# A change to a kernel

A Trainium2 kernel in Tile. Each change is traced through the code before it is run; then its result is given, and at the end why.

## The inputs

From the reference program:

~~~python
D_MODEL = 2048
BATCH = 1
SEQ = 256
DEPTH = 2
N_HEADS = 16
HEAD_DIM = 128
N_KV_HEADS = 4
Q_GROUP = N_HEADS // N_KV_HEADS
ATT_WIDTH = N_HEADS * HEAD_DIM
KV_WIDTH = N_KV_HEADS * HEAD_DIM
MOBA_BLOCK = 256
MOBA_TOPK = 3
Q_CHUNK = 128
SWA_WINDOW = 128
SWA_BLOCK = 128
NUM_BUCKETS = 32
MAX_DISTANCE = 128
D_FF = 5504
CONV_WIDTH = 3
N_A_LAYERS = DEPTH // 2
N_B_LAYERS = DEPTH - N_A_LAYERS
ALPHA = (2.0 * DEPTH) ** 0.25
BETA = (8.0 * DEPTH) ** -0.25
LN_EPS = 1e-5
NEG = -1e30
kernel_name = "yoco_moba_swa_convffn_deepnorm"
_drawn_inputs = setup_inputs
def setup_inputs(seed: int = 0) -> dict:
    key = jax.random.key(seed)
    ks = jax.random.split(key, 16)
    f32 = jnp.float32
    nrm = lambda k, shape, s: jax.random.normal(k, shape, f32) * s
    x = nrm(ks[0], (BATCH, SEQ, D_MODEL), 1.0)
    rel_bias = nrm(ks[1], (NUM_BUCKETS, N_HEADS), 0.5)
    qkv_scale = jnp.concatenate([jnp.ones((2 * ATT_WIDTH,), f32), jnp.full((ATT_WIDTH,), BETA, f32)])
    moba_w_qkv = nrm(ks[2], (N_A_LAYERS, D_MODEL, 3 * ATT_WIDTH), D_MODEL ** -0.5) * qkv_scale
    moba_w_o = nrm(ks[3], (N_A_LAYERS, ATT_WIDTH, D_MODEL), BETA * ATT_WIDTH ** -0.5)
    kv_scale = jnp.concatenate([jnp.ones((KV_WIDTH,), f32), jnp.full((KV_WIDTH,), BETA, f32)])
    swa_w_kv = nrm(ks[4], (D_MODEL, 2 * KV_WIDTH), D_MODEL ** -0.5) * kv_scale
    swa_w_q = nrm(ks[5], (N_B_LAYERS, D_MODEL, ATT_WIDTH), D_MODEL ** -0.5)
    swa_sinks = nrm(ks[6], (N_B_LAYERS, N_HEADS), 1.0)
    swa_w_o = nrm(ks[7], (N_B_LAYERS, ATT_WIDTH, D_MODEL), BETA * ATT_WIDTH ** -0.5)
    ffn_w_up = nrm(ks[8], (DEPTH, D_MODEL, 2 * D_FF), D_MODEL ** -0.5)
    ffn_conv_w = nrm(ks[9], (DEPTH, CONV_WIDTH, 2 * D_FF), CONV_WIDTH ** -0.5)
    ffn_conv_b = nrm(ks[10], (DEPTH, 2 * D_FF), 0.01)
    ffn_w_down = nrm(ks[11], (DEPTH, D_FF, D_MODEL), BETA * D_FF ** -0.5)
    ln_g = 1.0 + nrm(ks[12], (DEPTH, 2, D_MODEL), 0.02)
    ln_b = nrm(ks[13], (DEPTH, 2, D_MODEL), 0.02)
    return {"x": x, "rel_bias": rel_bias, "moba_w_qkv": moba_w_qkv, "moba_w_o": moba_w_o,
            "swa_w_kv": swa_w_kv, "swa_w_q": swa_w_q, "swa_sinks": swa_sinks, "swa_w_o": swa_w_o,
            "ffn_w_up": ffn_w_up, "ffn_conv_w": ffn_conv_w, "ffn_conv_b": ffn_conv_b,
            "ffn_w_down": ffn_w_down, "ln_g": ln_g, "ln_b": ln_b}
def setup_inputs(seed=0):
    import zlib
    import numpy as np
    out = dict(_drawn_inputs(seed))
    spreads = {}
    factors = {'swa_sinks': 25.728, 'ffn_conv_b': 8.0, 'rel_bias': 2.822, 'swa_w_q': 2.747}
    for name, (base, spread) in spreads.items():
        noise = np.random.default_rng([zlib.crc32(name.encode()), seed]).standard_normal(out[name].shape)
        drawn = base * np.exp(spread * noise) if base else spread * noise
        out[name] = __import__('jax').numpy.asarray(drawn.astype(out[name].dtype))
    for name, factor in factors.items():
        out[name] = (out[name] * factor).astype(out[name].dtype)
    return out
~~~

## The kernel

This version passes the check below. Parts that the changes do not touch are left out, as marked.

~~~python
import math
from contextlib import ExitStack
import numpy as np
import concourse.bass as bass
import concourse.tile as tile
from concourse import mybir
from concourse.masks import make_identity
from concourse._compat import with_exitstack
F32 = mybir.dt.float32
F32R = mybir.dt.float32r
AF = mybir.ActivationFunctionType
ALU = mybir.AluOpType
AX = mybir.AxisListType
P = 128
T = 256
D = 2048
KB = D // P
NH = 16
KVH = 4
GRP = NH // KVH
DFF = 5504
FT = DFF // P
NCH = D // 512
NBUCKET = 32
MAXD = 128
SWA = 128
ALPHA = math.sqrt(2.0)
EPS = 1e-5
NEG = -1e30
SCALE = P ** -0.5
UL = 384
RAW_BUFS = 4
HALF_BUFS = 4
AHEAD = HALF_BUFS - 1
HW = 1024
SPARE = 4
WARM = 18
COLS = 2 * (((0, 4), (4, 8), (8, 12), (12, 16)),)
# ... lines 39 to 46 stand in the diff
    stat = ctx.enter_context(tc.tile_pool(name="stat", bufs=4))
    big = ctx.enter_context(tc.tile_pool(name="big", bufs=1))
    wpool = ctx.enter_context(tc.tile_pool(name="wpool", bufs=RAW_BUFS))
    spool = ctx.enter_context(tc.tile_pool(name="spool", bufs=HALF_BUFS))
# ... lines 51 to 68 stand in the diff
    def home(tile, j):
        return [tile[:, k:k + 2, :].rearrange("p a b -> p (a b)") for k in (4 * j, 4 * j + 2)]
    def high_upto(i, behind=None):
        while todo["high"] <= min(i, n_halves - 1):
            s = todo["high"]
            if s in aside:
                wh, wl = home(*aside.pop(s))
            else:
                wh = spool.tile([P, HW], F32R, name="wh")
                wl = spool.tile([P, HW], F32R, name="wl")
            halves[s] = placed[s] = (wh, wl)
            for j, c in enumerate(pieces(s)):
                nc.scalar.activation(wh[:, c], raws[s][:, c], AF.Copy)
                if len(pieces(s)) > 1:
                    low_piece(s, c)
                if behind:
                    behind(j)
            todo["high"] += 1
    def low_piece(s, c):
        wh, wl = placed[s]
        nc.vector.tensor_tensor(out=wl[:, c], in0=raws[s][:, c], in1=wh[:, c].bitcast(F32), op=ALU.subtract)
    def split_upto(i, behind=None):
        while todo["low"] <= min(i, n_halves - 1):
            s = todo["low"]
# ... lines 93 to 101 stand in the diff
        fs = before.setdefault(slot["now"] + n, [])
        fs.insert(0 if first else len(fs), (f, a))
    def pe_at(n, f, *a):
        behind.setdefault(slot["now"] + n, []).append((f, a))
    def run(agenda):
        for n in sorted(n for n in agenda if n <= slot["now"]):
            for f, a in agenda.pop(n):
                f(*a)
    def step():
        run(behind)
        slot["now"] += 1
    nexth = {"i": 0}
    def take(ahead=AHEAD):
        i = nexth["i"]
        nexth["i"] += 1
        if i in reach:
            run(before)
        split_upto(max(i + ahead, reach.get(i, 0)))
        run(before)
        return halves.pop(i)
    xT = big.tile([P, KB, 2 * T], F32R, name="xT")
    res = big.tile([P, 2, D], F32, name="res")
# ... lines 124 to 155 stand in the diff
    for _ in range(WARM):
        nc.tensor.transpose(warm[:, 0:P], ident, ident)
    eps = const.tile([P, 1], F32, name="eps")
    nc.vector.memset(eps, EPS)
    sk = const.tile([P, NH], F32, name="sk")
    nsk = const.tile([P, NH], F32, name="nsk")
    junk = const.tile([P, 1], F32, name="junk")
    ud = dram.tile([2, NH, UL], F32, name="ud")
    band = dram.tile([2, NH, P, 2 * P], F32, name="band")
    def bias_table(pool):
        rb = pool.tile([NBUCKET, NH], F32, name="rb", bufs=1)
        oh = pool.tile([NBUCKET, UL], F32, name="oh", bufs=1)
        us = pool.tile([NH, 2, UL], F32, name="us", bufs=1)
        nc.sync.dma_start(rb, relb)
        nc.sync.dma_start(oh, onehot)
        nc.sync.dma_start(us, umask)
        nc.sync.dma_start(sk, bass.AP(tensor=sinks.tensor, offset=sinks.offset, ap=[[0, P], [1, NH]]))
        def table():
            pu = psum.tile([P, 512], F32, name="at")
            nc.tensor.matmul(pu[:NH, :UL], rb, oh, start=True, stop=True)
            for l in range(2):
# ... lines 177 to 188 stand in the diff
        o = acc[:, 0:T]
        for hf in range(2):
            wh, wl = take()
            for j in range(8):
                k = hf * 8 + j
                nc.tensor.matmul(acc, cols(wh, j), xT[:, k, :], start=(k == 0), stop=False)
            for j in range(8):
                k = hf * 8 + j
                nc.tensor.matmul(o, cols(wl, j), xT[:, k, 0:T], start=False, stop=(k == KB - 1))
            step()
    def ws_opening(accs, between, done):
        n0 = nexth["i"]
        nexth["i"] += 2 * len(accs)
        run(before)
        pair = [[halves.pop(n0 + 2 * u + i) for i in range(2)] for u in range(len(accs))]
        def high(u, t, ks):
            part = lambda a: a.rearrange("p (s t c) -> p s t c", s=2, t=2)[:, :, t, :]
            for k in ks:
                nc.tensor.matmul(part(accs[u]), cols(pair[u][k // 8][0], k % 8), part(xT[:, k, :]),
                                 start=(t == 0 and k == 0), stop=False)
        for u in range(len(accs)):
            between(u)
            high(u, 0, range(KB))
        for c in range(KB // 4):
            between(len(accs) + c)
            for u in range(len(accs)):
                high(u, 1, range(4 * c, 4 * c + 4))
        for u, acc in enumerate(accs):
            for k in range(KB):
                nc.tensor.matmul(acc[:, 0:T], cols(pair[u][k // 8][1], k % 8), xT[:, k, 0:T],
                                 start=False, stop=(k == KB - 1))
            step()
            step()
            done(u)
            run(before)
    class Moving:
        def __init__(self, src, nk):
            self.src, self.nk, self.half, self.pos = src, nk, None, 0
        def block(self, ahead=AHEAD):
            if self.pos % 2 == 0:
                self.half = take(ahead)
            j = self.pos % 2
            self.pos += 1
            return [w[:, j * 512:(j + 1) * 512] for w in self.half]
        def mm(self, acc, k, t, wh, wl):
            sh = self.src(k)[:, t * P:(t + 1) * P]
            sl = self.src(k)[:, T + t * P:T + (t + 1) * P]
            nc.tensor.matmul(acc, sh, wh, start=(k == 0), stop=False)
            nc.tensor.matmul(acc, sh, wl, start=False, stop=False)
            nc.tensor.matmul(acc, sl, wh, start=False, stop=(k == self.nk - 1))
        def tilewise(self, accs, k, n, done):
            blocks = []
            for t in range(2):
                for i in range(n):
                    if t == 0:
                        blocks.append(self.block(min(AHEAD, n // 2 - 1 - i // 2)))
                    self.mm(accs[t], k + i, t, *blocks[i])
                    if i % 2:
                        if t:
                            step()
                        done(t, i // 2)
                        if t:
                            run(before)
        def chunk(self, accs, early=None, late=None):
            k = 0
            if early:
                k = WINDOW_BLOCKS
                self.tilewise(accs, 0, k, early)
            last = WINDOW_BLOCKS if late else 0
            while k < self.nk - last:
                wh, wl = self.block()
                for t in range(2):
                    self.mm(accs[t], k, t, wh, wl)
                k += 1
                if self.pos % 2 == 0:
                    step()
            if late:
# ... lines 266 to 274 stand in the diff
        def settle():
            ring, h = homes()
            aside.update({w0 - len(ring) + j: x for j, x in enumerate(ring) if x})
            aside.update({w0 + SPARE + j: h[j] for j in range(4)})
            aside.update({n0 + 4: h[4], n0 + 5: h[5], n0 + 6: h[0], n0 + 7: h[1]})
            first = w0 - len(ring) - AHEAD
            for i in range(first, w0 + 3):
                reach[i] = i + min(AHEAD + (i - first) * 3 // 5, len(ring) - 1)
# ... lines 283 to 296 stand in the diff
            sd = stat.tile([P, 1], F32, name="sd")
            nc.scalar.activation(sd, ag[t][:, 1:2], AF.Sqrt, bias=eps, scale=1.0)
            if t:
                nc.scalar.activation(junk, eps, preload)
            rs[t] = stat.tile([P, 1], F32, name="rs")
            return sd
        def norm(t, c):
            cs = slice(c[0] * P, c[1] * P)
            z = res[:, t, cs]
            nc.vector.scalar_tensor_tensor(z, z, ag[t][:, 0:1], gb[:, 0, cs], op0=ALU.subtract, op1=ALU.mult)
            nc.vector.scalar_tensor_tensor(z, z, rs[t], gb[:, 1, cs], op0=ALU.mult, op1=ALU.add)
            if not after:
                nc.sync.dma_start(out[t * P:(t + 1) * P, cs], z)
        def turn(t, c):
            k0, k1 = c
            w = (k1 - k0) * P
            pt = psum.tile([P, 512], F32, name="at")
            for k in range(k0, k1):
                nc.tensor.transpose(pt[:, (k - k0) * P:(k - k0 + 1) * P], res[:, t, k * P:(k + 1) * P], ident)
            pt = pt[:, 0:w].rearrange("p (a b) -> p a b", b=P)
            nc.scalar.activation(xT[:, k0:k1, t * P:(t + 1) * P], pt, AF.Copy)
            return pt
        def low(t, c, pt):
            ks = slice(*c)
            nc.vector.tensor_tensor(out=xT[:, ks, T + t * P:T + (t + 1) * P], in0=pt,
                                    in1=xT[:, ks, t * P:(t + 1) * P].bitcast(F32), op=ALU.subtract)
        def late(t, i):
            last = i == WINDOW - 1
            if t == 0 and last:
                evac(NCH - 1, 0, accs[0])
                sd = moments(0)
                nc.vector.reciprocal(rs[0], sd)
                for c in COLS[0]:
                    norm(0, c)
            if t == 1 and after:
                if 3 <= i < 7:
                    c = COLS[0][i - 3]
                    low(0, c, turn(0, c))
                if 5 <= i < 7:
                    high_upto(n0 + i + 1)
            if t == 1 and last:
                evac(NCH - 1, 1, accs[1])
                sd = moments(1)
                nc.vector.reciprocal(rs[1], sd)
# ... lines 341 to 346 stand in the diff
                turnover()
            if n == 1 and after:
                settle()
            if n < NCH - 1:
                mv.chunk(accs)
                for t in range(2):
                    at(0, evac, n, t, accs[t])
            else:
                nc.scalar.activation(junk, eps, AF.Sqrt)
                mv.chunk(accs, late=late)
        return lambda c: norm(1, c), (lambda c: turn(1, c), lambda c, pt: low(1, c, pt))
    def attention(pool, l, h, qT, vt, kT, bias, oT):
        at_tile = lambda: psum.tile([P, 512], F32, name="at")
        L = pool.tile([P, 3 * P], F32, name="L", bufs=3)
        PT = pool.tile([P, 3 * P], F32, name="PT", bufs=3)
        nm = stat.tile([P, 2], F32, name="nm")
        S = {}
        tiles = ((0, slice(0, P)), (1, slice(P, 3 * P)))
        def scores():
            S["ps"] = ps = at_tile()
            nc.tensor.matmul(ps[:, 0:P], qT[:, 0:P], kT[:, 0:P], start=True, stop=True)
            nc.tensor.matmul(ps[:, P:3 * P], qT[:, P:T], kT[:, 0:T], start=True, stop=True)
        def logits():
            for t, c in tiles:
                nc.vector.scalar_tensor_tensor(L[:, c], S["ps"][:, c], SCALE, bias[:, h, (1 - t) * P:2 * P],
                                               op0=ALU.mult, op1=ALU.add)
# ... lines 373 to 375 left out
        def softmax():
            sm = stat.tile([P, 2], F32, name="sm")
            for t, c in tiles:
                nc.scalar.activation(L[:, c], L[:, c], AF.Exp, bias=nm[:, t:t + 1], scale=1.0, accum_out=sm[:, t:t + 1])
            if l:
                es = stat.tile([P, 2], F32, name="es")
                nc.scalar.activation(es, nm, AF.Exp, bias=sk[:, h:h + 1], scale=1.0)
                nc.vector.tensor_tensor(out=sm, in0=sm, in1=es, op=ALU.add)
            rs = stat.tile([P, 2], F32, name="rsm")
            nc.vector.reciprocal(rs, sm)
            for t, c in tiles:
                nc.vector.tensor_scalar(L[:, c], L[:, c], rs[:, t:t + 1], None, op0=ALU.mult)
        def transposes():
            S["pt"] = pt = at_tile()
# ... lines 390 to 397 left out
        def outputs():
            po = S["po"]
            nc.scalar.activation(oT[:, h, 0:T], po[:, 0:T], AF.Copy)
            nc.vector.tensor_tensor(out=oT[:, h, T:2 * T], in0=po[:, 0:T], in1=oT[:, h, 0:T].bitcast(F32),
                                    op=ALU.subtract)
        pe_at(0, scores)
        at(1, logits)
        at(2, softmax)
        pe_at(3, transposes)
        at(4, probabilities)
        pe_at(4, values)
        at(5, outputs)
    def layer_attention(l, rest, stage, turnover):
        oT = st
        kept = []
        if l:
            norm, turned = rest
            turn, low = turned
            n0 = nexth["i"]
            c = COLS[1]
            norm(c[0])
            norm(c[1])
            split_upto(n0 + 7)
            norm(c[2])
            def early(t, i):
                if t == 0 and i == 5:
                    pts = [turn(c[j]) for j in range(2)]
                    low(c[0], pts[0])
                    norm(c[3])
                    low(c[1], pts[1])
                if t == 0 and i == 7:
                    low(c[2], turn(c[2]))
                if t == 1 and i == 1:
                    low(c[3], turn(c[3]))
                if t == 1 and i < HALF_BUFS:
                    split_upto(n0 + 8 + i)
            kept = [acc_tile(), acc_tile()]
            Moving(lambda k: xT[:, k, :], KB).chunk(kept, early=early)
        pool = stage(f"att{l}")
        bias = pool.tile([P, NH, 2 * P], F32, name="bias", bufs=1)
        if l == 0:
            load_input(pool, lambda: bias_table(pool))
# ... lines 440 to 452 stand in the diff
                    nc.scalar.activation(vt[:, t, :], accs[t], AF.Copy)
            at(0, evac)
            return vt
        def feat_unit(name, bufs):
            acc = acc_tile()
            ws_unit(acc)
            o = pool.tile([P, T], F32, name=name, bufs=bufs)
            def evac():
                nc.scalar.activation(o, acc[:, T:2 * T], AF.Copy)
                nc.vector.tensor_tensor(out=o, in0=acc[:, 0:T], in1=o, op=ALU.add)
# ... lines 463 to 470 stand in the diff
                    k = feat_unit("kT", 4)
                    attention(pool, l, h, q, vt[:, :, j * P:(j + 1) * P], k, bias, oT)
        else:
            vt = v_group(kept)
            ks = [feat_unit("kT", KVH) for _ in range(KVH)]
            for h in range(NH):
                q = feat_unit("qT", 4)
                j = h // GRP
                attention(pool, l, h, q, vt[:, :, j * P:(j + 1) * P], ks[j], bias, oT)
        return project_out(lambda k: oT[:, k, :], NH, 2 * l, turnover.homes, AF.Gelu_apprx_tanh, turnover)
    class FeedForward:
        def __init__(self, l, stage):
            self.l, self.stage = l, stage
        def __call__(self):
# ... lines 485 to 494 stand in the diff
            l, pool = self.l, self.pool
            norm, (turn, low) = rest
            n0 = nexth["i"]
            cc = COLS[1]
            for c in cc[:3]:
                norm(c)
            def between(i):
                if i == OPENING - 1:
                    low(cc[0], turn(cc[0]))
                    norm(cc[3])
                if OPENING <= i < OPENING + 3:
                    c = cc[i - OPENING + 1]
                    low(c, turn(c))
                    if i > OPENING:
# ... lines 509 to 515 stand in the diff
                nc.vector.scalar_tensor_tensor(c[:, 1:T], h[:, 0:T - 1], w[:, 1:2], c[:, 1:T], op0=ALU.mult, op1=ALU.add)
                nc.vector.scalar_tensor_tensor(c[:, 2:T], h[:, 0:T - 2], w[:, 0:1], c[:, 2:T], op0=ALU.mult, op1=ALU.add)
            def gate(i, g, v):
                nc.vector.tensor_tensor(out=g, in0=g, in1=v, op=ALU.mult)
            def store(i, g):
# ... lines 521 to 536 stand in the diff
                if u < 2:
                    split_upto(n0 + 2 * OPENING + 2 * u + 1)
            ws_opening(accs, between, opened)
            for u in range(OPENING, 2 * FT):
                acc = acc_tile()
                ws_unit(acc)
                after(u, acc)
            homes = None
# ... lines 545 to 551 stand in the diff
            return held.enter_context(tc.tile_pool(name=name, bufs=2))
        rest = None
        for l in range(2):
            ff = FeedForward(l, stage)
            rest = ff.run(layer_attention(l, rest, stage, ff))
def _bucket(d):
    n = np.maximum(d, 0)
    me = NBUCKET // 2
    nf = np.maximum(n, 1).astype(np.float32)
    large = me + (np.log(nf / np.float32(me)) / np.float32(math.log(MAXD / me)) * np.float32(NBUCKET - me)).astype(np.int32)
    return np.where(n < me, n, np.minimum(large, NBUCKET - 1))
def _consts():
    d = 2 * P - 1 - np.arange(UL)
    onehot = (_bucket(d)[None, :] == np.arange(NBUCKET)[:, None]).astype(np.float32)
    m0 = np.where(d >= 0, 0.0, NEG).astype(np.float32)
    m1 = np.where((d >= 0) & (d < SWA), 0.0, NEG).astype(np.float32)
    return onehot, np.broadcast_to(np.stack([m0, m1]), (NH, 2, UL)).copy()
def _still(w):
    k, n = w.shape
    return w.reshape(2, k // P // 2, P, n // P, P).transpose(3, 0, 2, 1, 4).reshape(n // P, 2, P, HW)
def _moving(w):
# ... lines 573 to 589 stand in the diff
    parts.append(_still(w_kv[:, :512]).reshape(-1, P, HW))
    parts.append(_still(w_q).reshape(-1, P, HW))
    parts.append(_moving(w_o1))
    ffn(1)
    return np.concatenate(parts, 0)
def kernel(**inputs):
    import concourse.bacc as _bacc
    from concourse.bass_utils import run_bass_kernel_spmd as _run
    a = {k: np.asarray(v) for k, v in inputs.items()}
    x = a["x"].reshape(T, D)
    onehot, umask = _consts()
    cv = np.concatenate([a["ffn_conv_w"], a["ffn_conv_b"][:, None, :]], 1)
    cv = cv.reshape(2, 4, 2, FT, P).transpose(0, 4, 3, 2, 1)
# ... lines 603 to 608 stand in the diff
        "onehot": onehot,
        "umask": umask,
        "sinks": a["swa_sinks"],
        "conv": cv,
        "ln_g": a["ln_g"].reshape(4, D),
        "ln_b": a["ln_b"].reshape(4, D),
    }
    nc = _bacc.Bacc("TRN2", target_bir_lowering=False, num_devices=1)
    arrays, ap = {}, {}
    for name, v in host.items():
        v = np.ascontiguousarray(v)
        arrays[f"in_{name}_dram"] = v
# ... lines 621 to 627 stand in the diff
~~~

## The check

Each version is built for the chip and then run in the instruction-level simulator with its race detector on. The run must end, and the outputs must be finite and agree with the reference within bounds. A version can fail by a data race, a semaphore race, a deadlock, NaN or inf, wrong values, a read of memory that it has not written, or a refusal by the build. The simulator fills memory that was never written with NaN and refuses most reads of bytes that still belong to an earlier tile. Tile gives a tile its slot at its first write; tiles of one tag take their slots in the order in which the code first writes them, while other ready work may be reordered; a deadlock over slots is found when the kernel is built.

## Change 1, to the kernel above

~~~diff
--- before.py
+++ after.py
@@ -39,8 +39,23 @@
 WINDOW_BLOCKS = 2 * (HALF_BUFS + SPARE)
 WINDOW = WINDOW_BLOCKS // 2
 OPENING = 4
+TWO_ORDER = [(k, c) for k in range(12) for c in range(2)] + [(k, c) for c in range(2) for k in range(12, KB)]
+QUADS = ((10, 6), (10, 8))
+LEAD = (4, 2)
+S_EARLY = 8
+QUAD_LIST = [(l, n, p) for l in range(2) for n in range(2) for p in range(QUADS[l][n])]
+def quad_halves(l, n):
+    q = QUADS[l][n]
+    plain = [(k, c) for c in range(2) for k in range(2 * q, FT)]
+    two = lambda *b: ("w", *b, *(plain.pop(0) for _ in range(2 - len(b))))
+    order = [two() for _ in range(LEAD[n])]
+    for p in range(q):
+        order += [("t", p, 0), two((2 * p, 0)), ("t", p, 1), two((2 * p + 1, 0)), two((2 * p + 1, 1))]
+    return order + [two() for _ in range(len(plain) // 2)]
+def raw_halves(l, n):
+    return [h[1:] for h in quad_halves(l, n) if h[0] == "w"]
 @with_exitstack
-def trunk(ctx: ExitStack, tc: tile.TileContext, wst, xT_in, x_in, relb, onehot, umask, sinks, conv_in, ln_g, ln_b, out):
+def trunk(ctx: ExitStack, tc: tile.TileContext, wst, wq, xT_in, x_in, relb, onehot, umask, sinks, conv_in, ln_g, ln_b, out):
     nc = tc.nc
     ctx.enter_context(tc.manual_schedule())
     const = ctx.enter_context(tc.tile_pool(name="const", bufs=1))
@@ -51,18 +66,24 @@
     psum = ctx.enter_context(tc.tile_pool(name="psum", bufs=4, space=bass.MemoryType.PSUM))
     dram = ctx.enter_context(tc.tile_pool(name="dram", bufs=1, space=bass.MemoryType.DRAM))
     gbp = ctx.enter_context(tc.tile_pool(name="gbp", bufs=1))
-    n_halves = wst.shape[0]
+    tsum = {q: dram.tile([2, P, HW], F32, name=f"t{i}") for i, q in enumerate(QUAD_LIST)}
+    source, used = [], iter(range(wst.shape[0]))
+    for l, width in enumerate((4 * D + 2 * DFF, 2 * KVH * P + 2 * D + 2 * DFF)):
+        source += [wst[next(used)] for _ in range(width * D // (P * HW))]
+        for n in range(2):
+            source += [tsum[l, n, h[1]][h[2]] if h[0] == "t" else wst[next(used)] for h in quad_halves(l, n)]
+    n_halves = len(source)
     raws, halves, aside = {}, {}, {}
     todo = {"load": 0, "high": 0, "low": 0}
     reach, placed = {}, {}
     def pieces(u):
-        return (slice(0, HW // 2), slice(HW // 2, HW)) if u == 0 else (slice(0, HW),)
+        return (slice(0, HW // 2), slice(HW // 2, HW)) if u < 3 else (slice(0, HW),)
     def load_weights(behind=None):
         u = todo["load"]
         if u < n_halves:
             raws[u] = wpool.tile([P, HW], F32, name="raw")
             for j, c in enumerate(pieces(u)):
-                nc.sync.dma_start(raws[u][:, c], wst[u][:, c])
+                nc.sync.dma_start(raws[u][:, c], source[u][:, c])
                 if behind:
                     behind(j)
             todo["load"] += 1
@@ -93,9 +114,10 @@
             high_upto(s, behind)
             if len(pieces(s)) == 1:
                 low_piece(s, slice(0, HW))
-            raws.pop(s), placed.pop(s)
+            placed.pop(s)
+            raws.pop(s)
+            load_weights()
             todo["low"] += 1
-            load_weights()
     slot = {"now": 0}
     before, behind = {}, {}
     def at(n, f, *a, first=False):
@@ -124,32 +146,33 @@
     st = big.tile([P, NH, 2 * T], F32R, name="st")
     def load_input(pool, tables):
         xc = pool.tile([P, KB, T], F32, name="xc", bufs=1)
-        def load_x(k, n=2):
-            (nc.scalar if n == 1 else nc.sync).dma_start(xc[:, k:k + n], xT_in[:, k:k + n, :])
+        def load_x(k, n=2, queue=nc.sync):
+            queue.dma_start(xc[:, k:k + n], xT_in[:, k:k + n, :])
         def split_x(k, n=2):
             ks = slice(k, k + n)
             nc.scalar.activation(xT[:, ks, 0:T], xc[:, ks], AF.Copy)
             nc.vector.tensor_tensor(out=xT[:, ks, T:2 * T], in0=xc[:, ks], in1=xT[:, ks, 0:T].bitcast(F32),
                                     op=ALU.subtract)
-        load_weights(lambda j: load_x(j, 1))
-        for c in range(1, RAW_BUFS):
-            load_x(2 * c)
+        load_weights(lambda j: load_x(j, 1, nc.scalar))
+        for u in range(1, RAW_BUFS):
             load_weights()
+            if u < 3:
+                load_x(u + 1, 1)
+        load_x(4)
+        load_x(6)
         tables()
-        load_x(2 * RAW_BUFS)
         split_upto(0, lambda j: split_x(j, 1))
-        for c in range(1, KB // 2):
-            if c + RAW_BUFS < KB // 2:
-                load_x(2 * (c + RAW_BUFS))
-            if c < HALF_BUFS:
-                split_x(2 * c)
-                split_upto(c)
-            else:
-                at(c - HALF_BUFS, split_x, 2 * c)
-    def load_residual():
-        for t in range(2):
-            nc.gpsimd.dma_start(res[:, t, :], x_in[t * P:(t + 1) * P, :])
-    at(24, load_residual)
+        for u in range(1, 3):
+            split_upto(u)
+            split_x(u + 1, 1)
+        for k in range(4, KB, 2):
+            if k > 6:
+                at(k - 7, load_x, k)
+            at(k - 3, split_x, k)
+    def load_residual(t):
+        nc.sync.dma_start(res[:, t, :], x_in[t * P:(t + 1) * P, :])
+    for t in range(2):
+        at(44 + 4 * t, load_residual, t)
     ident = const.tile([P, P], F32, name="ident")
     make_identity(nc, ident)
     warm = psum.tile([P, 512], F32, name="at")
@@ -177,12 +200,31 @@
                 nc.vector.tensor_tensor(out=us[:, l], in0=pu[:NH, :UL], in1=us[:, l], op=ALU.add)
                 nc.gpsimd.dma_start(ud[l], us[:, l])
         pe_at(3, table)
+    def sum_weights(q, i):
+        j, t = QUAD_LIST.index(q), tsum[q]
+        block = lambda a, b: wq[j][:, a:a + b, :]
+        half = lambda k: t[k].rearrange("p (a b) -> p a b", b=512)
+        def twice(a):
+            return bass.AP(tensor=a.tensor, offset=a.offset, ap=[a.ap[0], [0, 2], [1, 512]])
+        if i == 0:
+            nc.gpsimd.dma_start(half(0), block(0, 2))
+            nc.gpsimd.dma_start(half(1), block(1, 2))
+        if i == 1:
+            nc.gpsimd.dma_start(half(0), twice(block(3, 1)), accum_op=ALU.add)
+        if i == 2:
+            nc.gpsimd.dma_start(half(1), twice(t[0][:, 0:512]), accum_op=ALU.add)
+        if i == 3:
+            nc.gpsimd.dma_start(t[1][:, 512:], wq[j][:, 1, :], accum_op=ALU.add)
+    def plan_sums(l, n0, step):
+        for j, q in enumerate(q for q in QUAD_LIST if q[0] == l):
+            for i in range(4):
+                at(n0 + (j + i) * step, sum_weights, q, i)
     def spread_bias(l, h0, h1):
         a = ud[l, h0:h1, :]
-        nc.gpsimd.dma_start(band[l, h0:h1], bass.AP(tensor=a.tensor, offset=a.offset + P - 1,
+        (nc.gpsimd if l else nc.sync).dma_start(band[l, h0:h1], bass.AP(tensor=a.tensor, offset=a.offset + P - 1,
                                                     ap=[[UL, h1 - h0], [-1, P], [1, 2 * P]]))
     def load_bias(bias, l, h0, h1):
-        nc.gpsimd.dma_start(bias[:, h0:h1, :], band[l, h0:h1].rearrange("h q j -> q h j"))
+        (nc.gpsimd if l else nc.sync).dma_start(bias[:, h0:h1, :], band[l, h0:h1].rearrange("h q j -> q h j"))
     def cols(w, j):
         return w[:, j * P:(j + 1) * P]
     def ws_unit(acc):
@@ -266,9 +308,19 @@
                 self.tilewise(accs, k, last, late)
     def acc_tile():
         return psum.tile([P, 512], F32, name="acc")
-    def project_out(src, nk, li, homes, preload, turnover=None):
+    def minus(out, a, b):
+        nc.vector.tensor_tensor(out=out, in0=a, in1=b, op=ALU.subtract)
+    def four_sums(f0, f1, out):
+        x = ((f0[:, 0:P], f1[:, 0:P]), (f0[:, P:T], f1[:, P:T]))
+        s = lambda i: out[:, (i - 1) * P:i * P]
+        minus(s(1), x[1][0], x[1][1])
+        minus(s(2), s(1), x[0][0])
+        minus(s(3), x[0][0], x[1][0])
+        nc.vector.tensor_tensor(out=s(4), in0=x[0][1], in1=s(2), op=ALU.add)
+    def project_out(src, nk, li, homes, preload, turnover=None, paired=None, early_sums=None):
         mv = Moving(src, nk)
-        w0 = nexth["i"] + (nk * NCH - WINDOW_BLOCKS) // 2
+        n_here = sum(len(quad_halves(li // 2, n)) for n in range(2)) if paired is not None else nk * NCH // 2
+        w0 = nexth["i"] + n_here - WINDOW
         n0 = w0 + WINDOW
         after = homes is not None
         aside.update({w0 + j: (xT, j) for j in range(SPARE)})
@@ -283,14 +335,116 @@
             for i, s in enumerate((4, 6, 7, 9, 11, 12, 13), w0 - 4):
                 reach[i] = min(max(reach[i], w0 + s), n0 + 5)
         stats = stat.tile([P, 2, NCH, 6], F32, name="stats", bufs=1, padded_shape=[P, 2, NCH, 10])
-        gb = gbp.tile([P, 2, D], F32, name="gb")
-        for i, a in enumerate((ln_g, ln_b)):
-            nc.gpsimd.dma_start(gb[:, i], bass.AP(tensor=a.tensor, offset=a.offset + li * D, ap=[[0, P], [1, D]]))
+        l = li // 2
+        def load_gb():
+            for i, a in enumerate((ln_g, ln_b)):
+                nc.gpsimd.dma_start(gb[:, i], bass.AP(tensor=a.tensor, offset=a.offset + li * D, ap=[[0, P], [1, D]]))
+        def add(out, a, b):
+            nc.vector.tensor_tensor(out=out, in0=a, in1=b, op=ALU.add)
         ag, rs = {}, {}
+        def fold(n, t, acc, first):
+            z = res[:, t, n * 512:(n + 1) * 512]
+            if first:
+                nc.vector.scalar_tensor_tensor(z, z, ALPHA, acc, op0=ALU.mult, op1=ALU.add)
+            else:
+                add(z, acc, z)
+        def measure(n, t):
+            nc.vector.bn_stats(stats[:, t, n, :], res[:, t, n * 512:(n + 1) * 512])
         def evac(n, t, acc):
-            z = res[:, t, n * 512:(n + 1) * 512]
-            nc.vector.scalar_tensor_tensor(z, z, ALPHA, acc, op0=ALU.mult, op1=ALU.add)
-            nc.vector.bn_stats(stats[:, t, n, :], z)
+            fold(n, t, acc, paired is None)
+            measure(n, t)
+        def sums(p):
+            f = paired[:, 0:2 * T].rearrange("p (a b) -> p a b", b=T)
+            def whole():
+                for i in range(2):
+                    y = src(2 * p + i).bitcast(F32)
+                    nc.vector.tensor_tensor(out=f[:, i], in0=y[:, 0:T], in1=y[:, T:2 * T], op=ALU.add)
+            def combine():
+                four_sums(f[:, 0], f[:, 1], paired[:, 2 * T:2 * T + 512])
+            def split():
+                a, b = quad_sums(p)
+                nc.scalar.activation(a, paired[:, 2 * T:2 * T + 512], AF.Copy)
+                minus(b, paired[:, 2 * T:2 * T + 512], a.bitcast(F32))
+            return whole, combine, split
+        def split_sums(p):
+            a, b = (xT[:, 2 * p + i:2 * p + 4:2, :] for i in range(2))
+            f = early_sums[:, p * 512:(p + 2) * 512].rearrange("p (a b) -> p a b", b=512)
+            nc.scalar.activation(a, f, AF.Copy)
+            minus(b, f, a.bitcast(F32))
+        def quad_sums(p):
+            if p < S_EARLY:
+                return xT[:, 2 * p, :], xT[:, 2 * p + 1, :]
+            o = (p - S_EARLY) * 1024
+            return late_sums[:, o:o + 512], late_sums[:, o + 512:o + 1024]
+        def two_chunks(n):
+            order = quad_halves(l, n // 2)
+            if n:
+                order = order[:-WINDOW]
+            place = lambda k, t: (src(k)[:, t * P:(t + 1) * P], src(k)[:, T + t * P:T + (t + 1) * P])
+            total = lambda p, i: tuple(a[:, (i - 1) * P:i * P] for a in quad_sums(p))
+            def products(h):
+                if h[0] == "t":
+                    p = h[1]
+                    return ((("s1", total(p, 1), 0), ("s3", total(p, 3), 1)),
+                            (("s2", total(p, 2), 0), ((0, 1), place(2 * p + 1, 1), 1)))[h[2]]
+                out = []
+                for j, (k, c) in enumerate(h[1:]):
+                    if k >= 2 * QUADS[l][n // 2]:
+                        out += [((c, t), place(k, t), j) for t in range(2)]
+                    elif k % 2 == 0:
+                        out.append(("a", place(k, 0), j))
+                    elif c == 0:
+                        out.append(((0, 0), place(k, 0), j))
+                    else:
+                        out.append(((1, 0), total(k // 2, 4), j))
+                return out
+            steps = [products(h) for h in order]
+            last = {key: hx for hx, ps in enumerate(steps) for key, _, _ in ps}
+            if n:
+                last[1, 0] = last[1, 1] = None
+            left = {key: sum(key == k for ps in steps for k, _, _ in ps) for key in last}
+            banks, begun = {}, set()
+            def bank(key):
+                if key not in banks:
+                    banks[key] = acc_tile() if isinstance(key, tuple) else psum.tile([P, 512], F32, name="at")
+                return banks[key]
+            def chain(ready):
+                w = [paired[:, i * 512:(i + 1) * 512] for i in range(3)]
+                at(0, nc.scalar.activation, w[0], banks["a"], AF.Copy)
+                for m, (name, op, i, j, c, t) in enumerate((("s2", ALU.add, 1, 0, 0, 0), ("s3", ALU.add, 2, 1, 0, 1),
+                                                            ("s1", ALU.subtract, 1, 1, 1, 0),
+                                                            ("s1", ALU.subtract, 2, 2, 1, 1))):
+                    m, later = (m, 0) if ready else (2 * m, 1)
+                    at(m, combine_banks, w[i], banks[name], w[j], op)
+                    at(m + later, fold, n + c, t, w[0 if name == "s2" else i], c > 0 or not ready)
+            def combine_banks(o, a, b, op):
+                nc.vector.tensor_tensor(out=o, in0=a, in1=b, op=op)
+            quads_end = max(last[k] for k in ("a", "s1", "s2", "s3"))
+            first_end = max(last[0, t] for t in range(2))
+            ready = first_end <= quads_end + 1
+            for hx, ps in enumerate(steps):
+                wh, wl = take()
+                for key, a, j in ps:
+                    left[key] -= 1
+                    c = slice(j * 512, (j + 1) * 512)
+                    stop = left[key] == 0 and last[key] is not None
+                    nc.tensor.matmul(bank(key), a[0], wh[:, c], start=key not in begun, stop=False)
+                    nc.tensor.matmul(bank(key), a[0], wl[:, c], start=False, stop=False)
+                    nc.tensor.matmul(bank(key), a[1], wh[:, c], start=False, stop=stop)
+                    begun.add(key)
+                step()
+                if ready and hx == max(first_end, quads_end):
+                    for t in range(2):
+                        at(0, fold, n, t, banks[0, t], True)
+                    chain(True)
+                    for t in range(2):
+                        at(4, measure, n, t)
+                if not ready and hx == quads_end:
+                    chain(False)
+                if not ready and hx == first_end:
+                    for t in range(2):
+                        at(max(9 - (first_end - quads_end), t), evac, n, t, banks[0, t])
+            return [banks[1, t] for t in range(2)]
         def moments(t):
             ag[t] = stat.tile([P, 2], F32, name="ag")
             nc.vector.bn_aggr(ag[t], stats[:, t, :, :])
@@ -341,6 +495,26 @@
                 if not after:
                     for c in COLS[1]:
                         norm(1, c)
+        if paired is not None:
+            late_sums = gbp.tile([P, 2 * D], F32R, name="gb")
+            for i, p in enumerate(range(0, S_EARLY, 2)):
+                at(i + 1, split_sums, p)
+            for p in range(S_EARLY, QUADS[l][0]):
+                for i, f in enumerate(sums(p)):
+                    at(S_EARLY // 2 + 3 + 4 * (p - S_EARLY) + i, f)
+            accs = two_chunks(0)
+            for t in range(2):
+                at(0, evac, 1, t, accs[t])
+            gb = gbp.tile([P, 2, D], F32, name="gb")
+            at(1, load_gb)
+            if after:
+                settle()
+            accs = two_chunks(2)
+            nc.scalar.activation(junk, eps, AF.Sqrt)
+            mv.tilewise(accs, nk - WINDOW_BLOCKS, WINDOW_BLOCKS, late)
+            return lambda c: norm(1, c), (lambda c: turn(1, c), lambda c, pt: low(1, c, pt))
+        gb = gbp.tile([P, 2, D], F32, name="gb")
+        load_gb()
         for n in range(NCH):
             accs = [acc_tile(), acc_tile()]
             if n == 1 and turnover:
@@ -440,13 +614,27 @@
         else:
             nc.vector.tensor_scalar(nsk, sk, -1.0, None, op0=ALU.mult)
         for i, h in enumerate(range(0, NH, 4)):
-            n = (4 + 8 * i, 4 * i)[l]
-            at(n, spread_bias, l, h, h + 4)
-            at(n, load_bias, bias, l, h, h + 4)
+            if l == 0:
+                at(8 + 14 * i, spread_bias, l, h, h + 4)
+            at((12 + 14 * i, 4 * i)[l], load_bias, bias, l, h, h + 4)
         def v_group(accs=None):
             if not accs:
                 accs = [acc_tile(), acc_tile()]
                 Moving(lambda k: xT[:, k, :], KB).chunk(accs)
+            return v_evac(accs)
+        def v_two_groups():
+            accs = [[acc_tile(), acc_tile()] for c in range(2)]
+            mv, vts = Moving(lambda k: xT[:, k, :], KB), []
+            for k, c in TWO_ORDER:
+                wh, wl = mv.block()
+                for t in range(2):
+                    mv.mm(accs[c][t], k, t, wh, wl)
+                if mv.pos % 2 == 0:
+                    step()
+                if k == KB - 1:
+                    vts.append(v_evac(accs[c]))
+            return vts
+        def v_evac(accs):
             vt = pool.tile([P, 2, 512], F32, name="vt", bufs=1 if l else 2)
             def evac():
                 for t in range(2):
@@ -463,8 +651,9 @@
             at(0, evac, first=True)
             return o
         if l == 0:
+            vts = v_two_groups()
             for g in range(NH // 4):
-                vt = v_group()
+                vt = vts[g] if g < 2 else v_group()
                 for j in range(4):
                     h = 4 * g + j
                     q = feat_unit("qT", 4)
@@ -485,10 +674,18 @@
             self.pool = pool = self.stage(f"ffn{self.l}")
             self.up = pool.tile([P, FT - NH, 2 * T], F32R, name="up", bufs=1)
             self.cw = pool.tile([P, FT, 2, 4], F32, name="cw", bufs=1)
+            self.work = pool.tile([P, 6, T], F32, name="work", bufs=1)
+            self.turn = [0, 0, 0]
             nc.gpsimd.dma_start(self.cw, conv_in[self.l])
+            if self.l == 0:
+                for h in range(0, NH, 4):
+                    spread_bias(1, h, h + 4)
         def homes(self):
             x, h = ([(tile, j) for j in range(n)] for tile, n in ((xT, SPARE), (self.up, 6)))
             return x + h[:4] + HALF_BUFS * [None] + h[4:], h
+        def place(self, n):
+            self.turn[n] ^= 1
+            return self.work[:, 2 * n + self.turn[n], :]
         def block(self, k):
             return st[:, k, :] if k < NH else self.up[:, k - NH, :]
         def run(self, rest):
@@ -509,7 +706,7 @@
                         split_upto(n0 + i + 1)
             def conv(i, s, acc, c):
                 w = self.cw[:, i, s, :]
-                h = pool.tile([P, T], F32, name="h")
+                h = self.place(0)
                 nc.scalar.activation(h, acc[:, T:2 * T], AF.Copy)
                 nc.vector.tensor_tensor(out=h, in0=acc[:, 0:T], in1=h, op=ALU.add)
                 nc.vector.tensor_scalar(c, h, w[:, 2:3], w[:, 3:4], op0=ALU.mult, op1=ALU.add)
@@ -521,16 +718,25 @@
                 b = self.block(i)
                 nc.scalar.activation(b[:, 0:T], g, AF.Copy)
                 nc.vector.tensor_tensor(out=b[:, T:2 * T], in0=g, in1=b[:, 0:T].bitcast(F32), op=ALU.subtract)
-            cs = {}
+            cs, gs, early = {}, {}, []
+            def sums(p):
+                if not early:
+                    early.append(gbp.tile([P, 2 * D], F32, name="gb"))
+                four_sums(gs.pop(2 * p), gs.pop(2 * p + 1), early[0][:, p * 512:(p + 1) * 512])
             def after(u, acc):
                 i, s = divmod(u, 2)
-                cs[s] = pool.tile([P, T], F32, name=f"c{s}")
+                cs[s] = self.place(1 + s)
                 at(0, conv, i, s, acc, cs[s])
                 if s == 0:
                     at(1, nc.scalar.activation, cs[0], cs[0], AF.Gelu_apprx_tanh)
                 else:
                     at(0, gate, i, cs[0], cs[1])
                     at(1, store, i, cs[0])
+                    if i < 2 * S_EARLY:
+                        gs[i] = cs[0]
+                        if i % 2:
+                            at(1, sums, i // 2)
+            plan_sums(l, 2, (4 * FT - 20) // (sum(QUADS[l]) + 3))
             accs = [acc_tile() for _ in range(OPENING)]
             def opened(u):
                 after(u, accs[u])
@@ -545,7 +751,8 @@
             if l == 0:
                 x, h = ([(tile, j) for j in range(n)] for tile, n in ((xT, SPARE), (st, 4)))
                 homes = lambda: (x + HALF_BUFS * [None], h + [(self.up, j) for j in range(2)])
-            return project_out(self.block, FT, 2 * l + 1, homes, AF.Exp)
+            return project_out(self.block, FT, 2 * l + 1, homes, AF.Exp,
+                               paired=self.work.rearrange("p a b -> p (a b)"), early_sums=early[0])
     with ExitStack() as held:
         def stage(name):
             held.close()
@@ -573,17 +780,31 @@
     k, n = w.shape
     b = w.reshape(k // P, P, n // 512, 512).transpose(2, 0, 1, 3).reshape(-1, 2, P, 512)
     return b.transpose(0, 2, 1, 3).reshape(-1, P, HW)
+def _moving_two(w):
+    b = w.reshape(KB, P, 2, 512)
+    return np.stack([b[k, :, c] for k, c in TWO_ORDER]).reshape(-1, 2, P, 512).transpose(0, 2, 1, 3).reshape(-1, P, HW)
+def _paired(w, l):
+    b = w.reshape(FT, P, NCH // 2, 2, 512).transpose(2, 0, 3, 1, 4)
+    seq = np.stack([b[n, k, c] for n in range(NCH // 2) for h in raw_halves(l, n) for k, c in h])
+    return seq.reshape(-1, 2, P, 512).transpose(0, 2, 1, 3).reshape(-1, P, HW)
+def _quads(w_down):
+    b = w_down.reshape(2, FT, P, NCH // 2, 2, 512)
+    return np.stack([np.stack([b[l, 2 * p + i, :, n, c] for i, c in ((0, 0), (1, 1), (1, 0), (0, 1))], 1)
+                     for l, n, p in QUAD_LIST])
 def _stream(w_qkv, w_o0, w_kv, w_q, w_o1, w_up, w_down):
     parts = []
     q, k, v = (w_qkv[:, i * D:(i + 1) * D] for i in range(3))
     for g in range(4):
         c = slice(512 * g, 512 * (g + 1))
-        parts.append(_moving(v[:, c]))
+        if g == 0:
+            parts.append(_moving_two(v[:, 0:1024]))
+        if g > 1:
+            parts.append(_moving(v[:, c]))
         parts.append(np.stack([_still(q[:, c]), _still(k[:, c])], 1).reshape(-1, P, HW))
     def ffn(l):
         up = w_up[l]
         parts.append(np.stack([_still(up[:, :DFF]), _still(up[:, DFF:])], 1).reshape(-1, P, HW))
-        parts.append(_moving(w_down[l]))
+        parts.append(_paired(w_down[l], l))
     parts.append(_moving(w_o0))
     ffn(0)
     parts.append(_moving(w_kv[:, 512:]))
@@ -603,6 +824,7 @@
     host = {
         "wst": _stream(a["moba_w_qkv"][0], a["moba_w_o"][0], a["swa_w_kv"], a["swa_w_q"][0], a["swa_w_o"][0],
                        a["ffn_w_up"], a["ffn_w_down"]),
+        "wq": _quads(a["ffn_w_down"]),
         "xT": x.reshape(T, KB, P).transpose(2, 1, 0),
         "x": x,
         "rel_bias": a["rel_bias"],
@@ -621,7 +843,7 @@
         ap[name] = nc.dram_tensor(f"in_{name}_dram", v.shape, mybir.dt.from_np(v.dtype), kind="ExternalInput").ap()
     o = nc.dram_tensor("out_0_dram", (T, D), F32, kind="ExternalOutput").ap()
     with tile.TileContext(nc) as tc:
-        trunk(tc, ap["wst"], ap["xT"], ap["x"], ap["rel_bias"], ap["onehot"], ap["umask"], ap["sinks"], ap["conv"],
+        trunk(tc, ap["wst"], ap["wq"], ap["xT"], ap["x"], ap["rel_bias"], ap["onehot"], ap["umask"], ap["sinks"], ap["conv"],
               ap["ln_g"], ap["ln_b"], o)
     r = _run(nc, [arrays], core_ids=[0])
     return r.results[0]["out_0_dram"].reshape(1, T, D)
~~~

### Trace

1. The diff in order.
 - Constants: `TWO_ORDER`, `QUADS`, `LEAD`, `S_EARLY`, `quad_halves`.
 - Stream: 34 DRAM tiles `tsum`, a list `source` replacing `wst[u]`, two pieces for halves 0 to 2, and a load moved ahead of `todo["low"] += 1`.
 - Input: new order of `load_x`/`split_x`; residual on sync.
 - `sum_weights`: accumulating gpsimd DMAs; bias DMAs rescheduled.
 - `project_out`: `four_sums`, `two_chunks`, `late_sums`, all eight PSUM banks, xT as a home for sums.
 - Attention: `v_two_groups`. FeedForward: `work` replaces tags h, c0, c1; `early` takes tag gb.
 - Host: `_moving_two`, `_paired`, `_quads`, input `wq`.

2. Algebra. With A[t][k], `four_sums` gives s1=A21-A22, s2=s1-A11, s3=A11-A21, s4=A12+s2. `_quads` stores B11, B22, B21, B12. `sum_weights` i=0 writes t0=[B11,B22], t1=[B22,B21]. i=1 adds B12 twice to t0. i=2 adds B11+B12 to both halves of t1, and i=3 adds B22 to the second. So T1=B11+B12, T3=B22+B12, T2=B11+B12+B22, T4=the sum of all four. Let a=A11·B11 and q1..q3=s1·T1, s2·T2, s3·T3. The Winograd form with these signs is C11=a+A12·B21, C21=a+q2+q3+A22·T4, C12=q1-(a+q2)+s4·B22, C22=q1-(a+q2+q3). `chain` computes w1=q2+w0, w2=q3+w1, w1=q1-w1, w2=q1-w2 and folds w0, w2, w1, w2 into (c,t)=(0,0),(0,1),(1,0),(1,1). `products` sends A12·B21 to (0,0), A22·T4 to (0,1) and s4·B22 to (1,0). It agrees.

3. Half counts. Is `plain` exhausted too early? q=10 gives 46 blocks: 8 in the lead, 30 in quads, 8 left; 4+50+4=58 halves. q=6: 62 blocks, 4+18, 40 left; 2+30+20=52. q=8: 54, 4+24, 26 left; 55. The last eight halves hold sixteen c=1 blocks, k=27..42, which is what `mv.tilewise(accs, nk - WINDOW_BLOCKS, ...)` consumes. `_paired` walks `raw_halves` in the same order as `source`.

4. Stream widths: layer 0 before down is (4·2048+11008)·2048/131072=300 halves; the merged V groups keep that count. `_stream` emits V for g=0 and 1 first, then Q,K of g=0 and g=1, as `v_two_groups` and the loop read them.

5. Does the kernel load a `tsum` before its sum is issued? `plan_sums` starts at slot 2 with step 152//19=8; the last call is at 2+18·8=146 for l=0, and 2+20·7=142 for l=1. Up takes 172 steps. The first `t` half is down index 4; splitting half s loads s+4, so the load comes at about take -3, slot 169. All writes precede it in program order, and Tile orders DRAM tiles by access.

6. Accumulating DMAs: the Trainium skill (DMA page) puts accumulation on GpSimd only and warns that another access to the same bytes must wait on the earlier semaphore. All are `nc.gpsimd`, destinations name each element once, and only the source repeats (`[0, 2]`). i=2 reads t0 after i=1, one step later. Successive stages touch some of the same bytes of one DRAM tile, so Tile inserts the waits.

7. Input. `load_x(j,1)` covers k=0,1; u=1,2 cover 2,3; then 4..7; `at(k-7)` covers 8..15. Splits: 0..3 directly, k at slot k-3. TWO_ORDER half k uses block k up to 11, and half 12 uses 12,13; split 12 is at slot 9, split 14 at 11. Each is early. Residual at slots 44 and 48 precedes any fold.

8. Bias. `table` is issued at slot 3, spread at 8+14i, load at 12+14i: 12, 26, 40, 54. First logits of the groups are near 21, 37, 61 and later. For l=1 the spread moves into `__call__` of layer 0, before load at 4i in layer 1.

9. `work`: 6·256·4=6144 bytes, equal to the three two-buffer tags. Is `gs[2p]` overwritten before `sums`? `place(1)` alternates; `sums` is at S+1 after unit 4p+3, and the next conv into the block of 2p is at S+2. `ws_unit` runs `before` at S+1 in its second `take`; in the opening, `run` drains sorted slots. Survives.

10. Tag gb: each tile is 16 KiB, one slot. Attention's gb is last read by `norm(cc[3])`, inside `between`; the first write of `early` comes after `opened`. `early` is read at slots 1..4, and `late_sums` is first written at 9. Its last reader is half 53 (p=9), and the new gb is loaded after all of `two_chunks(0)`. No wait cycle.

11. xT holds sums for p<8. The `split_sums` strided ranges are 2p,2p+2 and 2p+1,2p+3, ending at 15. Total p=0 is needed at half 4, written at slot 1; p=8 is needed at 44, written at 9. When do weight homes reclaim xT? In l=0's second chunk w0=44, ring length 8: half 36 goes to xT at take 33, while the last quad half is 31. l=1: half 47 is split at take 44, quads end at 41.

12. st home: half 48 is split at take 40 into st blocks 0..3, half 51 at take 42 into 12..15. c=1 plain k=12 is at half 36, k=15 at 38. Up home for half 56 comes at take 45 and k=19 is used by half 40. Nothing live is lost.

13. PSUM. Four `acc` and four `at` tiles equal the eight banks, one group per bank, so `start=key not in begun` clears no other group's bits (Trainium skill, PSUM page). n=0: quads_end=51, first_end=52, ready; chain ends four slots on. The (1,t) evac runs in the next chunk's first take, before the matmuls that need those slots. l=0 n=2: quads_end=29, first_end=36, not ready; folds finish at slot 37, evac of (0,t) at slot 39. l=1 n=2: 39 and 40, ready.

14. Residual scaling: ready case scales c=0 by `fold(...True)` before the chain adds, c=1 by the chain. The other case scales all four in the chain, and `evac` then only adds, since `paired is None` is false. ALPHA is applied once each. `measure` follows the last add for chunks 0, 1, 2, and `late` measures chunk 3.

15. Operands: `combine_banks` and `add` have one PSUM input at most, so the second-PSUM-read-as-zeros rule is not met. Exact in-place aliasing only. Stationary slices are [128,128] F32R.

16. `v_two_groups` fills four acc banks in creation order; c=0 is evacuated after half 13, c=1 by the first `take` of the q unit. Two vt slots hold g=0 and 1; g=2 waits only on heads already issued.

17. Precision: sums of four weights or activations grow magnitudes a little, but high and low parts are both kept, so the error stays near the former scheme. Riskiest are the DRAM accumulates read by the stream, closed by slot 146 against 169 and the per-tile ordering. No fault was found; a residual doubt is whether the builder takes every new DMA form. The forecast is a pass.

Verdict before the run: it passes the check (chance of passing: 83 in 100).

### Result

The version passed the check.

## Why change 1 passed

A near version read memory that it had not written, or went out of bounds:

~~~text
RuntimeError: Attempt to read data for sbuf tensor stats_16813 (id: 2169) accessed memory that's potentially conflicting with
  - stats_11450 (line 337, id: 1581)
~~~

From that version to this one:

~~~diff
--- before.py
+++ after.py
@@ -422,4 +422,5 @@
             quads_end = max(last[k] for k in ("a", "s1", "s2", "s3"))
             first_end = max(last[0, t] for t in range(2))
+            ready = first_end <= quads_end + 1
             for hx, ps in enumerate(steps):
                 wh, wl = take()
@@ -433,14 +434,13 @@
                     begun.add(key)
                 step()
-                ready = first_end <= quads_end
-                if hx == quads_end:
-                    if ready:
-                        for t in range(2):
-                            at(0, fold, n, t, banks[0, t], True)
-                    chain(ready)
-                    if ready:
-                        for t in range(2):
-                            at(4, measure, n, t)
-                if hx == first_end and not ready:
+                if ready and hx == max(first_end, quads_end):
+                    for t in range(2):
+                        at(0, fold, n, t, banks[0, t], True)
+                    chain(True)
+                    for t in range(2):
+                        at(4, measure, n, t)
+                if not ready and hx == quads_end:
+                    chain(False)
+                if not ready and hx == first_end:
                     for t in range(2):
                         at(max(9 - (first_end - quads_end), t), evac, n, t, banks[0, t])
~~~

The easiest place to break is the order between `measure(2, t)` and `moments(t)` in layer 1's feed-forward. For the chunk-2 pass there, `quads_end` is 39, `first_end` is 40 and 47 halves remain after `order[:-WINDOW]`. In `tilewise` the `t == 0` pass takes every block without a `step()`, so at `late(0, ...)`, where `moments(0)` is issued, the slot is still 47, counted from the pass's start.

`ready = first_end <= quads_end + 1` makes this case ready. At half 40 the slot has become 41, so `at(4, measure, n, t)` falls at 45 and runs in a take before 47. In layer 0 the pass has 36 against 29 and 44 halves; its evac falls at 39.

The near version tested `first_end <= quads_end`. Then 40 against 39 was not ready, and `at(max(9 - (first_end - quads_end), t), evac, ...)` put the measurement at 41+8=49. `bn_aggr` would read chunk 2's statistics before their write. The message reports a read through `stats_16813` of bytes conflicting with `stats_11450`, likely the preceding projection's tile in that `bufs=1` slot. The rule comes from the message and the check: most reads of bytes not yet written by the new tile are refused.

The trace in hindsight. The forecast was right. Steps 13 and 14 come nearest: step 13 has the correct ends (51 and 52, 29 and 36, 39 and 40), and step 14 says "`measure` follows the last add for chunks 0, 1, 2". Neither tests the other side, that every measurement for `t == 0` precedes `moments(0)`, issued while `tilewise` takes blocks without a step. With 45 against 47 that margin is two slots, and it is the one the near version lost. Step 17's precision estimate was a guess, and its named risk, the DRAM accumulates, was not where the near version broke. The pass settles the builder's acceptance of the new DMA forms; for a chip it settles nothing.

To carry over. When deferred work is placed by slot number, check each producer's slot against its consumer's as well as its inputs', and count takes that do not advance the slot, as in the `t == 0` pass of `tilewise`.
